# A change to a kernel

A Trainium2 kernel in raw Bass. Each change is traced through the code before it is run; then its result is given, and at the end why.

## The inputs

From the reference program:

~~~python
D_MODEL = 1024
BATCH = 1
SEQ = 512
DEPTH = 1
CTX_LEN = 256
GRID_W = 64
CHUNK = 64
EPS = 1e-6
GLA_HEADS = 4
GLA_DK = 64
GLA_DV = 128
GLA_INNER = GLA_HEADS * GLA_DV
GLA_RANK = 16
GLA_GATE_NORM = 16.0
SSD_HEADS = 8
SSD_P = 64
SSD_N = 64
SSD_GROUPS = 2
SSD_INNER = SSD_HEADS * SSD_P
SSD_CONV_DIM = SSD_INNER + 2 * SSD_GROUPS * SSD_N
CONV_K = 3
D_MIX = GLA_INNER + SSD_INNER
D_FF = -(-8 * D_MODEL // (3 * 256)) * 256
PROJ_SIZES = (GLA_HEADS * GLA_DK, GLA_HEADS * GLA_DK, GLA_INNER, GLA_INNER, 2 * GLA_RANK,
              SSD_INNER, SSD_CONV_DIM, 2 * SSD_HEADS)
D_IN_PROJ = sum(PROJ_SIZES)
PROJ_SPLITS = tuple(int(s) for s in np.cumsum(PROJ_SIZES)[:-1])
DEPTH_2 = 2
N_BRANCH = 4
BRANCH_WIDTH = 256
HEAD_DIM = 64
N_HEADS = BRANCH_WIDTH // HEAD_DIM
MLA_Q_RANK = 256
MLA_KV_RANK = 128
MLA_NOPE_DIM = 64
MLA_ROPE_DIM = 32
MLA_V_DIM = BRANCH_WIDTH // N_HEADS
ROPE_BASE = 10000.0
CONV_CH = BRANCH_WIDTH
CONV_WIDTH = 31
FORGET_BIAS_INIT = 3.0
TOP_K = 2
def setup_inputs(seed=0):
    out = dict(first_inputs(seed))
    for name, value in second_inputs(seed + 1).items():
        if name != "x":
            out[name + "_2"] = value
    return out
def setup_inputs(seed=0):
    import zlib
    import numpy as np
    out = dict(_drawn_inputs(seed))
    spreads = {}
    factors = {'conv_b': 4.02,
     'gla_bg_f': 2.769,
     'gla_bg_b': 2.969,
     'b_gate_2': 8.0,
     'b_forget_2': 56.232,
     'mla_q_norm_2': 8.0,
     'mla_kv_norm_2': 8.0,
     'conv_b_2': 6.546,
     'conv_ln_g_2': 7.291,
     'conv_ln_b_2': 8.0,
     'b_router_group_2': 4.623,
     'b_router_expert_2': 6.121}
    for name, (base, spread) in spreads.items():
        noise = np.random.default_rng([zlib.crc32(name.encode()), seed]).standard_normal(out[name].shape)
        drawn = base * np.exp(spread * noise) if base else spread * noise
        out[name] = jnp.asarray(drawn.astype(out[name].dtype))
    for name, factor in factors.items():
        out[name] = (out[name] * factor).astype(out[name].dtype)
    return out
~~~

## The kernel

This version passes the check below. Parts that the changes do not touch are left out, as marked.

~~~python
from contextlib import ExitStack, contextmanager
import numpy as np
import concourse.bass as bass
from concourse import mybir
F32 = mybir.dt.float32
F32R = mybir.dt.float32r
I32 = mybir.dt.int32
U32 = mybir.dt.uint32
ALU = mybir.AluOpType
ACT = mybir.ActivationFunctionType
AX = mybir.AxisListType
P = 128
D = 1024
KD = D // P
LAT, CTX = 512, 256
LT, CT = LAT // P, CTX // P
NT = LT + CT
HB = 512
# ... lines 19 to 29 left out
LAYERS = 2
# ... lines 31 to 37 left out
NE, EF = 32, 256
GROUPS, PER_GROUP = 4, 8
CAP = 80
OVER = (2 * LAT - 1) // CAP
XBLK = NE + OVER
MORE = (LAT - 1) // CAP
NEG = -1.0e30
# ... lines 45 to 53 left out
def build(nc, t):
    with ExitStack() as ctx:
# ... lines 56 to 61 left out
        def S(name):
            table = ring_sems if name in RING else layer_sems if inside["now"] else block_sems
            if name not in table:
                spare = [s for n, s in block_sems.items() if n not in taken] if table is layer_sems else []
                if spare:
                    n = next(n for n in block_sems if n not in taken)
                    taken.add(n)
                    table[name] = block_sems[n]
                else:
                    table[name] = ctx.enter_context(nc.semaphore(name if table is not layer_sems else "layer_" + name))
            return table[name]
# ... lines 73 to 83 left out
        ps = ctx.enter_context(nc.psum_tensor("banks", [P, 8, HB], F32))
        x_res = sb("x_res", [P, LT, D])
# ... lines 86 to 93 left out
        ident_r = sb("ident", [P, P], F32R)
        ident = ident_r[:, :].bitcast(F32)
        u_le = sb("u_le", [P, P])
        u_ge = sb("u_ge", [P, P])
        u_lt = sb("u_lt", [P, P])
        n_gt = sb("n_gt", [P, P])
        ones = sb("ones", [P, P])
# ... lines 101 to 107 left out
        stat = sb("stat", [P, 64])
# ... lines 109 to 128 left out
        def mm(out, pairs):
            pairs = list(pairs)
            for i, (l, r) in enumerate(pairs):
                last = nc.tensor.matmul(out, l, r, start=(i == 0), stop=(i == len(pairs) - 1))
            return last
# ... lines 134 to 189 left out
        def A(at, *shape):
            return cut(at, *shape)[0]
        def A_r(at, *shape):
            return cut(at, *shape, of=arena_r)[0]
# ... lines 194 to 277 left out
        def consts_pool(pool):
            g = nc.gpsimd
            ident, causal = A(24000, P), A(24128, P)
# ... lines 281 to 440 left out
        def turn_pe(pe, name, src, tiles, need, bank0=0, nk=KD, nb=TURN_BANKS):
# ... lines 442 to 453 left out
        def turn_act(act, name, tiles, write, bank0=0, nk=KD):
# ... lines 455 to 469 left out
        def modulated(chunk):
            def write(k, t0, w, src):
                r = 48 if t0 >= LT else 0
                return nc.scalar.activation(hT[:, k, t0 * P:t0 * P + w], src, ACT.Identity,
                                            scale=cols[:, r + 8 * (chunk + 1) + k:r + 8 * (chunk + 1) + k + 1],
                                            bias=cols[:, r + 8 * chunk + k:r + 8 * chunk + k + 1])
# ... lines 476 to 481 left out
        tok_of = lambda i: slice(i * P, (i + 1) * P)
# ... lines 483 to 1049 left out
        def post_tile(dve, name, y, i_post, i):
# ... lines 1051 to 1057 left out
            V.tensor_tensor(x_res[:, i, :], x_res[:, i, :], y[:, i, :], ALU.add).then_inc(S(name + "_x"), 1)
        def out_act(act):
# ... lines 1060 to 1067 left out
            for i in range(LT):
# ... lines 1069 to 1077 left out
                nc.scalar.activation(stat[:, 20 + i:21 + i], stat[:, i:i + 1], ACT.Sqrt, bias=eps_a[:, :], scale=1.0 / D).then_inc(S("ffn_rms"), 1)
# ... lines 1079 to 1083 left out
        def out_dve(dve):
            V = nc.vector
            def hat(i):
# ... lines 1087 to 1089 left out
                V.tensor_scalar(xf_hat[:, i, :], x_res[:, i, :], stat[:, 24 + i:25 + i], None, ALU.mult).then_inc(S("ffn_hat"), 1)
            def parts(i):
                for b in range(2):
# ... lines 1093 to 1096 left out
                    V.tensor_tensor(hT_r[:, at, tok_of(i)], hT[:, at, tok_of(i)], up_x_all[:, at, tok_of(i)].bitcast(F32), ALU.subtract).then_inc(S("up_x_lo"), 1)
# ... lines 1098 to 1116 left out
        def up_pe(pe):
            pe.wait_ge(S("up_x_lo"), 2 * LT)
            for u in range(UP):
                for q in range(4):
                    pe.wait_ge(S("unit_lo"), 4 * u + q + 1)
                    for f in range(2):
# ... lines 1123 to 1125 left out
                        for m in range(2):
                            c0 = 256 * m + P * f
# ... lines 1128 to 1225 left out
        ln_row = A(4096, 2, D)
# ... lines 1227 to 1250 left out
        sb_mask = A_r(17980, P)
# ... lines 1252 to 1256 left out
        f_row = A_r(17468, LAT)
        f_pick = A_r(4608, H2, P)
        fox_p = A(16384, 2, LAT)
        fox_pt = [A(6144, LT, LAT), A(8192, LT, LAT)]
        px_hi = [A_r(1024 + LAT * k, LAT) for k in range(4)] + [A_r(19516 + LAT * k, LAT) for k in range(4)]
        px_lo = [A_r(3072 + LAT * k, LAT) for k in range(2)] + [A_r(20540 + LAT * k, LAT) for k in range(2, KD)]
        gx_hi = [A_r(20480 + LAT * k, LAT) for k in range(KD)]
        w_br = A(6144, 4, 2, D)
        merged = A(14336, KD, LAT)
        mg_hi = A_r(6144, KD, LAT)
        mg_lo = A_r(14336, KD, LAT)
        gate_s = A(18432, 2, LAT)
        yT_lo = A_r(0, 4, 2, LAT)
# ... lines 1270 to 1304 stand in the diff
        ove_f = A(7932, OVER)
        ove_i = A(7944, OVER).bitcast(I32)
        go_f = A(7956, 2)
        go_i = A(7958, 2).bitcast(I32)
# ... lines 1309 to 1322 stand in the diff
        xt_lo = hT_all_r[:, 4096:4096 + 2 * KD * CAP].rearrange("p (c k n) -> p c k n", c=2, k=KD)
        ew_hi = hT_all_r[:, 0:4096].rearrange("p (h s k n) -> p h s k n", h=2, s=2, k=4)
        e_sil = hT_all[0:CAP, 5376:5376 + 2 * EF].rearrange("p (c n) -> p c n", c=2)
        e_h = A(23624, 2, EF)[0:CAP]
        ht_hi = A_r(12040, 2, 2, CAP)
        ht_lo = A_r(24136, 2, 2, CAP)
        dn_hi = A_r(0, 2, D)
        dn_hi_last = hT_all_r[:, 0:2 * D].rearrange("p (f n) -> p f n", f=2)
        yb = A(12360, 2, D)[0:CAP]
        comb = A(14408, LT, 2, D)
        e_diag = A(22600, 2 * LT, P)
        rope = sb("rope", [P, 2, LT, RD])
        iota = sb("iota", [P, CAP])
        tok_f = sb("tok_f", [P, 2 * LT])
        seen_over = sb("seen_over", [P, 1])
        past = sb("past", [P, 2, MORE])
# ... lines 1339 to 1361 left out
        def yb_open_pool(pool):
            for c in range(2):
                nc.gpsimd.dma_start(y_rows[2 * LAT:2 * LAT + 1, 0:P], ident[0:1, :]).then_inc(S(f"yb_out{c}"), 16)
# ... lines 1365 to 1372 left out
        def rope_pe(pe):
            pe.wait_ge(S("pos_float"), 1)
            nc.tensor.transpose(ps[:, 6, 0:LT], pos_f[:, :], ident[0:LT, 0:LT]).then_inc(S("pos_acc"), 1)
# ... lines 1376 to 1398 left out
        def at_layer(name, lay):
            return t[name][bass.ds(lay, 1)]
        const_rows = ((0, "mla_q_norm_2", 2), (2, "mla_kv_norm_2", 1), (3, "b_gate_2", 32), (97, "conv_b_2", 2),
                      (99, "conv_ln_g_2", 2), (101, "conv_ln_b_2", 2))
        def layer_const_act(act, lay, j):
            if j < len(const_rows):
                r, name, n = const_rows[j]
                act.dma_start(rows_tmp[r:r + n, :], at_layer(name, lay).rearrange("a (k p) -> (a k) p", p=P)).then_inc(S("rows_in"), 16)
            elif j == len(const_rows):
                act.dma_start(rows_tmp[35:97, :], at_layer("conv_w_2", lay).rearrange("a w (k p) -> (a w k) p", p=P)).then_inc(S("rows_in"), 16)
            else:
                act.dma_start(f_bias[:, :], at_layer("b_forget_2", lay).broadcast_to([P, H2])).then_inc(S("rows_in"), 16)
# ... lines 1411 to 1421 left out
        def mla_pe(pe, R):
            def z0_tile(i):
                if i >= 2:
                    pe.wait_ge(S("z0_hat"), i - 1)
                mm(ps[:, 4 + i % 2, 0:420], [(hT[:, k, tok_of(i)], slot(N_Z0)[:, k, 0:420]) for k in range(KD)]).then_inc(S("z0_acc"), 1)
# ... lines 1427 to 1433 left out
            def uq_tile(i):
# ... lines 1435 to 1437 left out
                mm(ps[:, 2, 0:384], [(cq_t[:, k, tok_of(i)], slot(N_UQ)[:, k, 0:384]) for k in range(2)]).then_inc(S("uq_acc"), 1)
                mm(ps[:, 3, :], [(ckv_t[:, tok_of(i)], slot(N_UQ)[:, 2, :])]).then_inc(S("uq_acc"), 1)
# ... lines 1440 to 1456 left out
            nc.tensor.transpose(ps[:, 7, 0:103], rows_tmp[0:103, :], ident[0:103, 0:103]).then_inc(S("c2_acc"), 1)
# ... lines 1458 to 1475 left out
        def mla_act(act, lay):
            A_ = nc.scalar.activation
            def z0_root(i):
# ... lines 1479 to 1484 left out
                A_(stat[:, 8 + 2 * i:10 + 2 * i], stat[:, 2 * i:2 * i + 2], ACT.Sqrt, bias=eps_b[:, :]).then_inc(S("z0_rms"), 1)
# ... lines 1486 to 1500 left out
            def q_turned(i):
                act.wait_ge(S("mqk_acc"), 2 * i + 1)
                A_(mq_t[0:MD, :, tok_of(i)], ps[0:MD, 6, :].rearrange("p (h n) -> p h n", n=P), ACT.Copy).then_inc(S("mqk_qfree"), 1)
# ... lines 1504 to 1610 left out
        def soft_pe(pe, nm, q, k, v, p, pt, row=None):
# ... lines 1612 to 1812 left out
        def conv_mean_pe(pe):
            pe.wait_ge(S("f_row_out"), 2)
            mm(ps[:, SMALL_BANK, :], [(ones[:, :], c_acc[:, k, :]) for k in range(2)]).then_inc(S("cv_mean"), 1)
        def conv_var_pe(pe):
            pe.wait_ge(S("cv_sq"), 1)
            mm(ps[:, SMALL_BANK, :], [(ones[:, :], c_sq[:, k, :]) for k in range(2)]).then_inc(S("cv_var"), 1)
# ... lines 1819 to 1825 left out
        def conv_root_act(act):
# ... lines 1827 to 1829 left out
            nc.scalar.activation(c_rs, c_rs, ACT.Exp, scale=-0.5).then_inc(S("cv_std"), 1)
        def conv_hat_dve(dve):
            dve.wait_ge(S("cv_std"), 1)
            nc.vector.tensor_tensor(c_acc, c_acc, c_rs[:, None, :].to_broadcast([P, 2, LAT]), ALU.mult).then_inc(S("glu_hat"), 1)
        def conv_silu_act(act):
            act.wait_ge(S("glu_hat"), 1)
            for k in range(2):
                nc.scalar.activation(yT[:, 2, k, :], c_acc[:, k, :], ACT.Silu, scale=c2[:, 99 + k:100 + k],
                                     bias=c2[:, 101 + k:102 + k])
# ... lines 1839 to 1846 left out
        def fsum_dve(dve):
            dve.wait_ge(S("f_row_out"), 1)
            nc.vector.scalar_tensor_tensor(f_row[F_LOW:F_ROWS, :], ps[0:H2, SMALL_BANK, :], -1.0, f_row[0:H2, :].bitcast(F32), ALU.mult, ALU.subtract).then_inc(S("f_row_out"), 1)
# ... lines 1850 to 1857 left out
        def sb_pe(pe):
            def logits(s):
                r, k, q0 = sb_step(s)
                if s >= 2:
                    pe.wait_ge(S("sb_own"), s - 1)
                for e in range(2):
                    bank = ps[:, sb_bank(s) + e, :]
                    nc.tensor.matmul(bank[:, q0:LAT], s_k[:, r, tok_of(k)], s_q[:, 2 * r + e, q0:LAT], start=True, stop=False)
                    last = nc.tensor.matmul(bank[:, q0:q0 + P], ident_r[:, :], sb_mask, start=False, stop=True)
                last.then_inc(S("sb_z"), 1)
# ... lines 1868 to 1908 left out
        def sb_act(act):
            A_ = nc.scalar.activation
            nc.scalar.preload_act_table_set(EXP_LN)
            for s in range(SB_STEPS + 1):
                if s < SB_STEPS:
# ... lines 1914 to 1922 left out
                    A_(tt, tt, ACT.Ln, bias=one_c[:, :]).then_inc(S("sb_ln"), 1)
                if s:
# ... lines 1925 to 1927 left out
                    A_(a, a, ACT.Exp).then_inc(S("sb_exp"), 1)
# ... lines 1929 to 1937 left out
        def sb_dve(dve):
            V = nc.vector
            for s in range(SB_STEPS):
# ... lines 1941 to 1948 left out
                V.scalar_tensor_tensor(a, sb_z(s, q0), 0.0, sb_t[:, s % 2, :, q0:LAT], ALU.min, ALU.subtract).then_inc(S("sb_own"), 1)
# ... lines 1950 to 1965 left out
        def gate_sp(sp, lay, R):
            w = at_layer("w_in_2", lay).rearrange("a (k p) n -> p (a k) n", p=P)
            for j in range(8):
                n, c0 = N_GT + j, 2468 + j * HB
                load(sp, n, R, [(slot(n)[:, 0:4, :], w[:, 0:4, c0:c0 + HB]), (slot(n)[:, 4:8, :], w[:, 4:8, c0:c0 + HB])])
            wo = at_layer("w_o_2", lay).rearrange("a (k p) n -> p (a k) n", p=P)
            for j in range(2):
                n, c0 = N_WO + j, j * HB
                load(sp, n, R, [(slot(n)[:, 0:4, :], wo[:, 0:4, c0:c0 + HB]), (slot(n)[:, 4:8, :], wo[:, 4:8, c0:c0 + HB])])
        def gate_pe(pe, R):
            for j in range(8):
                br, half = divmod(j, 2)
                n = N_GT + j
                for q in range(4):
# ... lines 1980 to 1982 left out
                    for d in range(4):
# ... lines 1984 to 1989 left out
                        if q == 3:
                            if d == 0:
                                pe.wait_ge(S("br_lo"), branch_at(j) + 1)
                            c0 = half * HB + d * P
                            mm3(ps[:, 4 + d, :], [(wb_hi[:, k, d * P:(d + 1) * P], w_br_lo[:, br, k, c0:c0 + P], yb_hi[:, k, :], yT_lo[:, br, k, :])
# ... lines 1995 to 2000 left out
            for q in range(4):
                pe.wait_ge(S("mg_lo"), 2 * q + 2)
                pe.wait_ge(S("unit_lo"), U_GT + 32 + q + 1)
                for i in range(LT):
                    last = mm3(ps[:, i, :], [(mg_hi[:, k, tok_of(i)], mg_lo[:, k, tok_of(i)], hi_cols(q, e, 0, HB), slot_lo(N_WO)[:, k, :])
                                             for e, k in enumerate((2 * q, 2 * q + 1))], q == 0, q == 3)
                    if q == 3:
# ... lines 2008 to 2014 stand in the diff
                if i == 0:
                    pe.wait_ge(S("unit_lo"), U_GT + 36 + q + 1)
# ... lines 2017 to 2022 stand in the diff
        U_GT = 4 * len(pj_jobs)
        def gate_run(c, split, merged_part, branch_parts):
            if c:
                split(c, 1)
# ... lines 2027 to 2042 left out
        def gate_act(act, lay, R):
# ... lines 2044 to 2048 left out
            for br in range(4):
                act.dma_start(w_br[:, br, :, :], at_layer("w_branch_2", lay)[:, br, :, :].rearrange("a (k p) n -> p (a k) n", p=P)).then_inc(S("wbr_in"), 16)
# ... lines 2051 to 2061 left out
            for j in range(8):
# ... lines 2063 to 2065 left out
                for d in range(4):
# ... lines 2067 to 2071 left out
                    nc.scalar.activation(gate_s[:, g % 2, :], ps[:, d, :], ACT.Sigmoid, bias=c2[:, col:col + 1]).then_inc(S("gt_sig"), 1)
# ... lines 2073 to 2080 left out
        def gate_dve(dve):
# ... lines 2082 to 2090 left out
            def branch_parts(j):
                if j % 2 == 0:
                    dve.wait_ge(S("br_hi"), branch_at(j))
                    V.tensor_tensor(yT_lo[:, j // 2, :, :], yT[:, j // 2, :, :], yb_hi.bitcast(F32), ALU.subtract).then_inc(S("br_lo"), 1)
                dve.wait_ge(S("br_hi"), branch_at(j) + 1)
                V.tensor_tensor(wb_cols(w_br_lo, j), wb_cols(w_br, j), wb_hi.bitcast(F32), ALU.subtract).then_inc(S("br_lo"), 1)
# ... lines 2097 to 2111 left out
            for q in range(4):
                dve.wait_ge(S("unit_hi"), U_GT + 36 + q + 1)
                V.tensor_tensor(wo_unit(ring_r, q), wo_unit(ring, q), wo_hi[:, q, :, :].bitcast(F32), ALU.subtract).then_inc(S("unit_lo"), 1)
# ... lines 2115 to 2120 left out
        def wo_tile_dve(dve, i):
            dve.wait_ge(S("wo_acc"), LT + i + 1)
            x = x_res[:, i, HB:D]
            nc.vector.scalar_tensor_tensor(x, x, ALPHA, ps[:, 4 + i % 2, :], ALU.mult, ALU.add).then_inc(S("wo_free"), 1)
            dve.drain()
            ln_stats(dve, "ln1", i, (1,))
        def ln_load(act, lay, which):
            act.dma_start(ln_row[:, 0, :], at_layer(which + "_g_2", lay).broadcast_to([P, D])).then_inc(S(which + "_in"), 16)
            act.dma_start(ln_row[:, 1, :], at_layer(which + "_b_2", lay).broadcast_to([P, D])).then_inc(S(which + "_in"), 16)
        def ln2_act(act):
            def turned(i):
                act.dma_start(t["out"][0][tok_of(i), :], x_res[:, i, :]).then_inc(S("out_done"), 16)
                x_turn_act(act, "x_turn", i, 4 + 2 * (i % 2))
            for i in range(LT):
                act.wait_ge(S("ln2_var"), i + 1)
                nc.scalar.activation(stat[:, i:i + 1], mv[:, i, 1:2], ACT.Sqrt, bias=eps_b[:, :]).then_inc(S("ln2_std"), 1)
# ... lines 2137 to 2140 left out
            turned(LT - 1)
        def ln_stats(dve, which, i, halves):
            V = nc.vector
            for j in halves:
                V.bn_stats(bn[:, i, j, :], x_res[:, i, j * HB:(j + 1) * HB])
# ... lines 2146 to 2152 stand in the diff
            V.reciprocal(stat[:, 8 + i:9 + i], stat[:, i:i + 1])
            if i == 0:
# ... lines 2155 to 2353 stand in the diff
            pool.wait_ge(S("rows_out"), LT * 16)
        def ex_up(b):
            return N_EX + max(2 * b - 1, 0)
        def ex_down(b):
            return N_EX + min(2 * b + 2, 2 * NE - 1)
# ... lines 2359 to 2368 left out
        def over_blocks(eng):
            eng.wait_ge(S("over_ready"), 1)
            return eng.value_load(go_i[0:1, 0:1], min_val=0, max_val=OVER)
        def overflows(eng):
            return eng.If(over_blocks(eng) > 0)
        def experts_sp(sp, lay, R):
# ... lines 2375 to 2405 left out
            with sp.If(n_over > 0):
# ... lines 2407 to 2413 left out
                sp.wait_ge(S("ov_dn"), OVER + 1)
# ... lines 2415 to 2429 left out
        def experts_pe(pe, lay, R):
# ... lines 2431 to 2461 left out
                pe.wait_ge(S("ex_ht"), b + 1)
                pe.wait_ge(S("ex_yb"), b + 1)
                rows_out(c, ex_down(n)).then_inc(S("ex_dn"), 1)
            def first():
                turn_x(0, 0, 0)
# ... lines 2467 to 2472 stand in the diff
                down(b - 1, 1 - c, n - 1)
                turn_h(b, c)
            def last():
                b = NE - 1
                up(b, 1, b)
# ... lines 2478 to 2483 left out
            def overflow_pe():
                with overflows(pe):
                    pe.wait_ge(S("ex_yb"), NE + 1)
                    with pe.Fori(0, OVER, 1) as k:
# ... lines 2488 to 2521 left out
        def experts_act(act, lay, R):
# ... lines 2523 to 2586 left out
            with overflows(act):
# ... lines 2588 to 2603 left out
                act.wait_ge(S("ov_free"), OVER + 1)
# ... lines 2605 to 2608 left out
        def experts_dve(dve, lay):
# ... lines 2610 to 2617 left out
            def down_lo(n, hi=dn_hi):
                return V.tensor_tensor(dn_rows(ring_r, n), dn_rows(ring, n), hi.bitcast(F32), ALU.subtract)
            def hidden_lo(c):
                flat_ = lambda x: x[:, c, :, :].rearrange("p a n -> p (a n)")
                return V.tensor_tensor(flat_(ht_lo), ps[:, 6, 0:2 * CAP], flat_(ht_hi).bitcast(F32), ALU.subtract)
# ... lines 2623 to 2633 left out
                down_lo(ex_down(n)).then_inc(S("ex_dl"), 1)
            def h_lo(b, c):
                dve.wait_ge(S("ex_hh"), b + 1)
                hidden_lo(c).then_inc(S("ex_ht"), 1)
            def first():
# ... lines 2639 to 2653 stand in the diff
                mult(b, c)
                x_lo(b + 1, 1 - c)
                w_lo(b + 1, n + 1, 1)
                h_lo(b, c)
            def last():
# ... lines 2659 to 2665 left out
            with overflows(dve):
                with dve.Fori(0, OVER, 1) as k:
# ... lines 2668 to 2678 left out
        def experts_pool(pool, lay, done):
# ... lines 2680 to 2712 left out
            with overflows(pool):
                before = pool.value_load(go_i[0:1, 1:2], min_val=0, max_val=LAYERS - 1) * (16 * OVER)
# ... lines 2715 to 2717 left out
                with pool.Fori(0, OVER, 1) as k:
# ... lines 2719 to 2721 left out
                    pool.wait_ge(S("ov_in"), before + 16 * k + 16)
# ... lines 2723 to 2725 left out
                    pool.wait_ge(S("ov_out"), before + 16 * k + 16)
# ... lines 2727 to 2945 left out
~~~

## The check

Each version is built for the chip and then run in the instruction-level simulator with its race detector on. The run must end, and the outputs must be finite and agree with the reference within bounds. A version can fail by a data race, a semaphore race, a deadlock, NaN or inf, wrong values, a read of memory that it has not written, or a refusal by the build. The simulator fills memory that was never written with NaN and refuses most reads of bytes that still belong to an earlier tile.

## Change 1, to the kernel above

~~~diff
--- before.py
+++ after.py
@@ -1270,35 +1270,36 @@
         yb_hi = A_r(19456, 2, LAT)
         wb_hi = A_r(4096, 2, HB)
         w_br_lo = A_r(6144, 4, 2, D)
-        w_rt = A(10240, KD, 36)
-        b_rt = A(10528, 2)
-        lgT = A(10532, LAT)
-        lg = A(6468, LT, 36)
-        gp8 = A(11044, LT, 8)
-        over_t = A(11080, MORE, NE)
-        past_t = A(11300, 2 * LT, MORE)
+        w_rt = A(3480, KD, 40)
+        b_row = A(3800, 40)
+        lg = A(2048, LT, 40)
+        over_t = A(6468, MORE, NE)
+        past_t = A(6660, 2 * LT, MORE)
         wo_hi = A_r(20480, 4, 2, HB)
-        gmx = A(6644, LT, 8)
-        gix = A(6676, LT * 8).bitcast(U32).rearrange("p (a b) -> p a b", a=LT)
-        emx = A(6708, LT, 8)
-        eix = A(6740, LT * 8).bitcast(U32).rearrange("p (a b) -> p a b", a=LT)
+        gmx = A(2208, LT, 8)
+        gix = A(2240, LT * 8).bitcast(U32).rearrange("p (a b) -> p a b", a=LT)
+        emx = A(2272, LT, 8)
+        eix = A(2304, LT * 8).bitcast(U32).rearrange("p (a b) -> p a b", a=LT)
+        gidx = A(2336, LT)
+        g_out = A(2340, LT, 4)
+        inside_g = A(2356, LT, NE)
+        eid = A(2484, LT, 2)
+        oh = A(2492, LT, 2, NE)
+        ohs_r = A_r(2748, LT, NE)
+        rt_t = A(2876, 2 * LT, NE)
+        r_ = A(3132, 2 * LT)
+        before_r = A_r(3140, P)
+        ones_r = A_r(3268, P)
+        slot_rank = A(3396, CAP)
+        floor_c = A(3476, 1)
+        dump_c = A(3477, 1)
         gex = A(6772, LT, 4)
-        gohm = A(6788, LT, 4)
-        gsel = A(6804, LT, 4, 8)
-        ing = A(6932, LT, 8)
         grp_p = A(6964, LT)
-        gidx = A(6968, LT)
         e_w = A(6972, 2, LT)
-        eid = A(6980, 2, LT)
-        oh = A(6988, 2, LT, NE)
-        ohs = A(7244, LT, NE)
-        rank = A(7372, LT, NE)
         cnt = A(7500, NE)
         over_n = A(7532, NE)
         over_end = A(7564, NE)
         over_at = A(7596, NE)
-        rt_t = A(7628, 2 * LT, NE)
-        r_ = A(7884, 2 * LT)
         o_ = A(7892, 2 * LT)
         q_ = A(7900, 2 * LT)
         b_ = A(7908, 2 * LT)
@@ -1309,14 +1310,14 @@
         ove_t = A(7960, OVER, NE)
         tok_tab = A(8344, XBLK).bitcast(I32)[0:CAP, :]
         row_tab = A(11720, XBLK).bitcast(I32)[0:CAP, :]
-        tab_f = A(11764, XBLK)[0:CAP, :]
-        tab_t = A(11808, XBLK)[0:CAP, :]
+        tok_f32 = A(11764, XBLK)[0:CAP, :]
+        row_f32 = A(11808, XBLK)[0:CAP, :]
+        row_fix = A(11854, XBLK)[0:CAP, :]
         tok_cur = [A(8388, 1).bitcast(I32)[0:CAP, :], A(8389, 1).bitcast(I32)[0:CAP, :]]
-        tab_0 = A(11854, XBLK)[0:1, :]
         row_cur = [A(11852, 1).bitcast(I32)[0:CAP, :], A(11853, 1).bitcast(I32)[0:CAP, :]]
-        pl_oh = A(18432, 2 * LT, CAP)
-        bl_oh = A(19072, 2 * LT, XBLK)
-        slot_rank = A(19424, CAP)
+        pl_oh = A_r(18432, 2 * LT, CAP)
+        bl_oh = A_r(19072, 2 * LT, 2, NE)
+        bl_over = A_r(19584, 2 * LT, 2, OVER)
         xg = A(8392, 2, D)[0:CAP]
         hT_all, hT_all_r = (m[:, :, :].rearrange("p k n -> p (k n)") for m in (hT, hT_r))
         xt_hi = A_r(10440, 2, KD, CAP)
@@ -2008,7 +2009,7 @@
                         last.then_inc(S("wo_acc"), 1)
                 if q < 3:
                     last.then_inc(S("unit_used"), 1)
-        def wo_tile_pe(pe, i):
+        def wo_tile_pe(pe, i, between=None):
             if i >= 2:
                 pe.wait_ge(S("wo_free"), i - 1)
             for q in range(4):
@@ -2017,6 +2018,8 @@
                 last = mm3(ps[:, 4 + i % 2, :], [(mg_hi[:, k, tok_of(i)], mg_lo[:, k, tok_of(i)], wo_hi[:, q, e, :], slot_lo(N_WO + 1)[:, k, :])
                                                  for e, k in enumerate((2 * q, 2 * q + 1))], q == 0, q == 3,
                            ("chunk_free",) if i + q == 0 else ())
+                if q == 1 and between:
+                    between()
             last.then_inc(S("wo_acc"), 1)
             if i == LT - 1:
                 pe.drain().then_inc(S("chunk_free"), 1)
@@ -2146,7 +2149,7 @@
             if halves[-1] == 1:
                 dve.drain()
                 V.bn_aggr(mv[:, i, :], bn[:, i, :, :]).then_inc(S(which + "_var"), 1)
-        def ln_tile(dve, which, i):
+        def ln_tile(dve, which, i, parts=1):
             V = nc.vector
             x = x_res[:, i, :]
             dve.wait_ge(S(which + "_std"), i + 1)
@@ -2155,199 +2158,225 @@
                 dve.wait_ge(S(which + "_in"), 32)
             V.scalar_tensor_tensor(x, x, mv[:, i, 0:1], ln_row[:, 0, :], ALU.subtract, ALU.mult)
             dve.drain()
-            V.scalar_tensor_tensor(x, x, stat[:, 8 + i:9 + i], ln_row[:, 1, :], ALU.mult, ALU.add).then_inc(S(which + "_rows"), 1)
+            for a in range(parts):
+                c = slice(a * D // parts, (a + 1) * D // parts)
+                V.scalar_tensor_tensor(x[:, c], x[:, c], stat[:, 8 + i:9 + i], ln_row[:, 1, c], ALU.mult, ALU.add).then_inc(S(which + "_rows"), 1)
         def route_load(act, lay):
             act.dma_start(w_rt[:, :, 0:4], at_layer("w_router_group_2", lay).rearrange("a (k p) n -> p (a k) n", p=P)).then_inc(S("wrt_in"), 16)
-            act.dma_start(w_rt[:, :, 4:36], at_layer("w_router_expert_2", lay).rearrange("a (k p) n -> p (a k) n", p=P)).then_inc(S("wrt_in"), 16)
-            act.dma_start(b_rt[0:4, 0:1], at_layer("b_router_group_2", lay).rearrange("a n -> n a")).then_inc(S("wrt_in"), 16)
-            act.dma_start(b_rt[4:36, 0:1], at_layer("b_router_expert_2", lay).rearrange("a n -> n a")).then_inc(S("wrt_in"), 16)
+            act.dma_start(w_rt[:, :, 8:40], at_layer("w_router_expert_2", lay).rearrange("a (k p) n -> p (a k) n", p=P)).then_inc(S("wrt_in"), 16)
+            act.dma_start(b_row[:, 0:4], at_layer("b_router_group_2", lay).broadcast_to([P, GROUPS])).then_inc(S("wrt_in"), 16)
+            act.dma_start(b_row[:, 8:40], at_layer("b_router_expert_2", lay).broadcast_to([P, NE])).then_inc(S("wrt_in"), 16)
         def route_act(act, lay):
             A_ = nc.scalar.activation
-            def shifted(i):
-                act.wait_ge(S("lg_tok"), i + 1)
-                A_(lgT[0:36, tok_of(i)], ps[0:36, 6 + i % 2, 0:P], ACT.Identity, bias=b_rt[0:36, 0:1]).then_inc(S("lg_bias"), 1)
-            act.wait_ge(S("wrt_in"), 4 * 16)
             for i in range(LT):
                 act.wait_ge(S("ln1_var"), i + 1)
                 A_(stat[:, i:i + 1], mv[:, i, 1:2], ACT.Sqrt, bias=eps_b[:, :]).then_inc(S("ln1_std"), 1)
-                act.wait_ge(S("ln1_rows"), i + 1)
+                for h in range(2):
+                    act.wait_ge(S("m_turned"), 2 * i + h + 1)
+                    A_(hT[:, 4 * h:4 * h + 4, tok_of(i)], ps[:, 2 * (i % 2) + h, :].rearrange("p (k n) -> p k n", n=P), ACT.Copy).then_inc(S("m_copied"), 1)
+                act.wait_ge(S("ln1_rows"), 2 * i + 2)
                 act.dma_start(x_rows[i * P:(i + 1) * P, :], x_res[:, i, :]).then_inc(S("rows_out"), 16)
-                act.wait_ge(S("m_turned"), i + 1)
-                A_(hT[:, :, tok_of(i)], ps[:, 2 * (i % 2):2 * (i % 2) + 2, :].rearrange("p a (b n) -> p (a b) n", n=P), ACT.Copy).then_inc(S("m_copied"), 1)
-                if i:
-                    shifted(i - 1)
-            shifted(LT - 1)
             ln_load(act, lay, "ln2")
             act.wait_ge(S("lg_shift"), 1)
-            A_(gex, gex, ACT.Exp).then_inc(S("lg_exp"), 1)
-            act.wait_ge(S("e_diff"), 1)
-            A_(e_w[:, 1, :], e_w[:, 1, :], ACT.Exp).then_inc(S("e_exp"), 1)
+            A_(gex, gex, ACT.Exp)
+            A_(e_w[:, 1, :], e_w[:, 1, :], ACT.Exp).then_inc(S("ex_gates"), 1)
         def route_pe(pe):
             def turn_tile(i):
-                pe.wait_ge(S("ln1_rows"), i + 1)
                 pe.wait_ge(S("wo_half"), LT)
-                if i >= 2:
-                    pe.wait_ge(S("m_copied"), i - 1)
-                for k in range(KD):
-                    last = nc.tensor.transpose(ps[:, 2 * (i % 2) + k // 4, (k % 4) * P:(k % 4 + 1) * P], x_res[:, i, k * P:(k + 1) * P], ident[:, :])
-                last.then_inc(S("m_turned"), 1)
+                for h in range(2):
+                    pe.wait_ge(S("ln1_rows"), 2 * i + h + 1)
+                    if i >= 2:
+                        pe.wait_ge(S("m_copied"), 2 * i + h - 3)
+                    for k in range(4 * h, 4 * h + 4):
+                        last = nc.tensor.transpose(ps[:, 2 * (i % 2) + h, (k % 4) * P:(k % 4 + 1) * P], x_res[:, i, k * P:(k + 1) * P], ident[:, :])
+                    last.then_inc(S("m_turned"), 1)
             def logits(i):
                 if i == 0:
                     pe.wait_ge(S("wrt_in"), 4 * 16)
-                pe.wait_ge(S("m_copied"), i + 1)
-                mm(ps[0:36, 6 + i % 2, 0:P], [(w_rt[:, k, :], hT[:, k, tok_of(i)]) for k in range(KD)]).then_inc(S("lg_tok"), 1)
-            def back(i):
-                pe.wait_ge(S("lg_bias"), i + 1)
-                return nc.tensor.transpose(ps[:, 4, 64 * i:64 * i + 36], lgT[0:36, tok_of(i)], ident[0:36, 0:36])
+                    pe.wait_ge(S("wrt_zero"), 1)
+                if i >= 2:
+                    pe.wait_ge(S("lg_read"), i - 1)
+                for k in range(KD):
+                    if k % 4 == 0:
+                        pe.wait_ge(S("m_copied"), 2 * i + k // 4 + 1)
+                    last = nc.tensor.matmul(ps[:, 6 + i % 2, 0:40], hT[:, k, tok_of(i)], w_rt[:, k, :], start=(k == 0), stop=(k == KD - 1))
+                last.then_inc(S("lg_acc"), 1)
             for i in range(LT):
-                wo_tile_pe(pe, i)
+                wo_tile_pe(pe, i, (lambda: logits(i - 2)) if i >= 2 else None)
                 if i:
                     turn_tile(i - 1)
-                if i >= 2:
-                    logits(i - 2)
             logits(LT - 2)
-            pe.wait_ge(S("wo_free"), LT - 1)
-            back(0)
-            back(1)
             turn_tile(LT - 1)
-            back(2)
             logits(LT - 1)
-            back(LT - 1).then_inc(S("lg_acc"), 1)
-            pe.wait_ge(S("chosen"), 1)
-            def count(c0, c1, before, tiles, start=False, stop=False):
-                return nc.tensor.matmul(ps[:, 3, c0:c1], before[:, :], ohs[:, tiles, :].rearrange("p t n -> p (t n)"), start=start, stop=stop)
-            for m in range(LT):
-                count(NE * (m + 1), NE * (LT + 1), ones, slice(0, LT - m), start=(m == 0))
-            count(NE, NE * LT, u_lt, slice(1, LT))
-            count(0, NE, u_lt, slice(0, 1), stop=True).then_inc(S("rank_acc"), 1)
+            def count(c0, c1, which, tiles, start=False, stop=False):
+                return nc.tensor.matmul(ps[:, 5, c0:c1], which, tiles, start=start, stop=stop)
+            pe.wait_ge(S("wo_free"), LT)
+            pe.wait_ge(S("chosen"), 2)
+            for s in range(LT - 1):
+                count(NE * (s + 1), NE * (LT + 1), ones_r, ohs_r[:, s:s + 1, :].to_broadcast([P, LT - s, NE]), start=(s == 0))
+            count(0, NE, before_r, ohs_r[:, 0, :])
+            count(NE, NE * (LT - 1), before_r, ohs_r[:, 1:LT - 1, :])
+            pe.wait_ge(S("chosen"), 3)
+            count(NE * LT, NE * (LT + 1), ones_r, ohs_r[:, LT - 1, :])
+            count(NE * (LT - 1), NE * LT, before_r, ohs_r[:, LT - 1, :], stop=True).then_inc(S("rank_acc"), 1)
             pe.wait_ge(S("placed"), 1)
-            mm(ps[0:CAP, 6, 0:XBLK], [(pl_oh[:, j, :], bl_oh[:, j, :]) for j in range(2 * LT)]).then_inc(S("tab_acc"), 1)
+            for j in range(2 * LT):
+                last = nc.tensor.matmul(ps[0:CAP, 4, 0:2 * NE], pl_oh[:, j, :], bl_oh[:, j, :, :].rearrange("p a n -> p (a n)"),
+                                        start=(j == 0), stop=(j == 2 * LT - 1))
+            last.then_inc(S("tab_acc"), 1)
+        def token_of(a, b, n):
+            return tok_f[:, None, a:b].to_broadcast([P, 2, b - a]).rearrange("p j t -> p t j")[:, :, :, None].to_broadcast([P, b - a, 2, n])
+        def row_of(a, b, n):
+            return tok_f[:, :].rearrange("p (j t) -> p t j", j=2)[:, a:b, :][:, :, :, None].to_broadcast([P, b - a, 2, n])
+        def by_tile(v):
+            return v.rearrange("p (t j) -> p t j", t=LT)
+        def chosen_dve(dve, a, b):
+            V = nc.vector
+            dr = dve.drain
+            for i in range(a, b):
+                dve.wait_ge(S("lg_acc"), i + 1)
+                V.tensor_tensor(lg[:, i, :], ps[:, 6 + i % 2, 0:40], b_row, ALU.add).then_inc(S("lg_read"), 1)
+            dr()
+            for i in range(a, b):
+                V.max(gmx[:, i, :], lg[:, i, 0:8])
+            dr()
+            for i in range(a, b):
+                V.max_index(gix[:, i, :], gmx[:, i, :], lg[:, i, 0:8])
+            dr()
+            V.tensor_copy(gidx[:, a:b], gix[:, a:b, 0])
+            dr()
+            V.tensor_tensor(g_out[:, a:b, :], iota[:, None, 0:GROUPS].to_broadcast([P, b - a, GROUPS]), gidx[:, a:b, None].to_broadcast([P, b - a, GROUPS]), ALU.not_equal)
+            dr()
+            for i in range(a, b):
+                V.scalar_tensor_tensor(inside_g[:, i, :].rearrange("p (g e) -> p g e", g=GROUPS), g_out[:, i, :, None].to_broadcast([P, GROUPS, PER_GROUP]), NEG,
+                                       lg[:, i, 8:40].rearrange("p (g e) -> p g e", g=GROUPS), ALU.mult, ALU.add)
+            dr()
+            for i in range(a, b):
+                V.max(emx[:, i, :], inside_g[:, i, :])
+            dr()
+            for i in range(a, b):
+                V.max_index(eix[:, i, :], emx[:, i, :], inside_g[:, i, :])
+            dr()
+            V.tensor_copy(eid[:, a:b, :], eix[:, a:b, 0:2])
+            dr()
+            V.tensor_tensor(oh[:, a:b, :, :], iota[:, None, None, 0:NE].to_broadcast([P, b - a, 2, NE]), eid[:, a:b, :][:, :, :, None].to_broadcast([P, b - a, 2, NE]), ALU.is_equal)
+            dr()
+            V.tensor_tensor(ohs_r[:, a:b, :], oh[:, a:b, 0, :], oh[:, a:b, 1, :], ALU.add).then_inc(S("chosen"), 1)
+            bl = bl_oh[:, 2 * a:2 * b, :, :].rearrange("p (t j) c n -> p t j c n", j=2)
+            V.tensor_tensor(bl[:, :, :, 0, :], oh[:, a:b, :, :], token_of(a, b, NE), ALU.mult)
+            V.tensor_tensor(bl[:, :, :, 1, :], oh[:, a:b, :, :], row_of(a, b, NE), ALU.mult)
+        def tables(dve, tok, row, c0, c1):
+            V = nc.vector
+            V.tensor_scalar(tok_f32[:, c0:c1], tok, -1.0, floor_c[0:CAP, :], ALU.add, ALU.max)
+            dve.drain()
+            V.tensor_copy(tok_tab[:, c0:c1], tok_f32[:, c0:c1])
+            dve.drain().then_inc(S("tabbed" if c0 == 0 else "ov_tabbed"), 1)
+            V.tensor_scalar(row_f32[:, c0:c1], row, -1.0, None, ALU.add)
+            dve.drain()
+            V.tensor_scalar(row_fix[:, c0:c1], row_f32[:, c0:c1], 0.0, dump_c[0:CAP, :], ALU.is_lt, ALU.mult)
+            dve.drain()
+            V.tensor_tensor(row_f32[:, c0:c1], row_f32[:, c0:c1], row_fix[:, c0:c1], ALU.add)
+            dve.drain()
+            V.tensor_copy(row_tab[:, c0:c1], row_f32[:, c0:c1])
         def route_dve(dve):
             V = nc.vector
             dr = dve.drain
-            V.memset(gp8, NEG)
+            V.memset(w_rt[:, :, 4:8], 0.0)
+            V.memset(b_row[:, 4:8], NEG)
+            V.tensor_scalar(floor_c, tok_f[:, 0:1], 1.5, -1.0, ALU.is_lt, ALU.add)
+            V.tensor_scalar(dump_c, tok_f[:, 0:1], 1.5, 2.0 * LAT + 1.0, ALU.is_lt, ALU.mult)
+            V.tensor_copy(before_r, u_lt[:, :])
+            V.tensor_copy(ones_r, ones[:, :])
+            dr().then_inc(S("wrt_zero"), 1)
             wo_tile_dve(dve, 0)
             for i in range(1, LT):
-                ln_tile(dve, "ln1", i - 1)
+                ln_tile(dve, "ln1", i - 1, 2)
+                if i == LT - 1:
+                    dve.wait_ge(S("wrt_in"), 4 * 16)
+                    chosen_dve(dve, 0, 1)
                 wo_tile_dve(dve, i)
-            ln_tile(dve, "ln1", LT - 1)
-            dr()
-            dve.wait_ge(S("lg_acc"), 1)
-            lg_ps = ps[:, 4, 0:256].rearrange("p (t n) -> p t n", t=LT)
-            V.tensor_copy(gp8[:, :, 0:4], lg_ps[:, :, 0:4])
-            V.tensor_copy(lg, lg_ps[:, :, 0:36])
-            dr()
-            for i in range(LT):
-                V.max(gmx[:, i, :], gp8[:, i, :])
-            dr()
-            for i in range(LT):
-                V.max_index(gix[:, i, :], gmx[:, i, :], gp8[:, i, :])
-            V.tensor_tensor(gex, lg[:, :, 0:4], gmx[:, :, 0:1].to_broadcast([P, LT, 4]), ALU.subtract).then_inc(S("lg_shift"), 1)
-            dve.wait_ge(S("lg_exp"), 1)
-            V.tensor_reduce(grp_p, gex, AX.X, ALU.add)
-            dr()
-            V.tensor_copy(gidx, gix[:, :, 0])
-            V.reciprocal(grp_p, grp_p)
-            dr()
-            V.tensor_tensor(gohm, iota[:, None, 0:4].to_broadcast([P, LT, 4]), gidx[:, :, None].to_broadcast([P, LT, 4]), ALU.is_equal)
-            dr()
-            V.tensor_tensor(gsel, lg[:, :, 4:36].rearrange("p t (g e) -> p t g e", g=GROUPS),
-                            gohm[:, :, :, None].to_broadcast([P, LT, GROUPS, PER_GROUP]), ALU.mult)
-            dr()
-            V.tensor_reduce(ing, gsel.rearrange("p t g e -> p t e g"), AX.X, ALU.add)
-            dr()
-            for i in range(LT):
-                V.max(emx[:, i, :], ing[:, i, :])
-            dr()
-            for i in range(LT):
-                V.max_index(eix[:, i, :], emx[:, i, :], ing[:, i, :])
-            V.tensor_tensor(e_w[:, 1, :], emx[:, :, 1], emx[:, :, 0], ALU.subtract).then_inc(S("e_diff"), 1)
-            dve.wait_ge(S("e_exp"), 1)
-            V.tensor_scalar(e_w[:, 0, :], e_w[:, 1, :], 1.0, None, ALU.add)
-            for j in range(2):
-                V.tensor_copy(eid[:, j, :], eix[:, :, j])
-            dr()
-            V.reciprocal(e_w[:, 0, :], e_w[:, 0, :])
-            for j in range(2):
-                V.scalar_tensor_tensor(eid[:, j, :], gidx, float(PER_GROUP), eid[:, j, :], ALU.mult, ALU.add)
-            dr()
-            V.tensor_tensor(e_w[:, 0, :], e_w[:, 0, :], grp_p, ALU.mult)
-            for j in range(2):
-                V.tensor_tensor(oh[:, j, :, :], iota[:, None, 0:NE].to_broadcast([P, LT, NE]), eid[:, j, :][:, :, None].to_broadcast([P, LT, NE]), ALU.is_equal)
-            dr()
-            V.tensor_tensor(e_w[:, 1, :], e_w[:, 1, :], e_w[:, 0, :], ALU.mult)
-            V.tensor_tensor(ohs, oh[:, 0, :, :], oh[:, 1, :, :], ALU.add)
-            dr().then_inc(S("chosen"), 1)
+            ln_tile(dve, "ln1", LT - 1, 2)
+            chosen_dve(dve, 1, LT - 1)
+            dve.wait_ge(S("slots_in"), 1)
+            chosen_dve(dve, LT - 1, LT)
+            V.tensor_tensor(gex, lg[:, :, 0:4], gmx[:, :, 0:1].to_broadcast([P, LT, 4]), ALU.subtract)
+            V.tensor_tensor(e_w[:, 1, :], emx[:, :, 1], emx[:, :, 0], ALU.subtract)
+            dr().then_inc(S("lg_shift"), 1)
             dve.wait_ge(S("rank_acc"), 1)
-            V.tensor_copy(rank, ps[:, 3, 0:128].rearrange("p (t n) -> p t n", t=LT))
-            V.tensor_copy(cnt, ps[:, 3, 128:160])
-            dr()
-            V.tensor_tensor(over_t, cnt[:, None, :].to_broadcast([P, MORE, NE]), past[:, 0, :][:, :, None].to_broadcast([P, MORE, NE]), ALU.is_gt)
-            dr()
-            V.tensor_reduce(over_n, over_t.rearrange("p m e -> p e m"), AX.X, ALU.add)
-            dr()
-            V.tensor_tensor_scan(over_end, ones[:, 0:NE], over_n, 0.0, ALU.mult, ALU.add)
-            dr()
-            V.tensor_tensor(over_at, over_end, over_n, ALU.subtract)
-            ohf = oh.rearrange("p j t e -> p j (t e)")
-            tf = rt_t.rearrange("p (j t) e -> p j (t e)", j=2)
-            V.tensor_tensor(tf, ohf, rank.rearrange("p t e -> p (t e)")[:, None, :].to_broadcast([P, 2, LT * NE]), ALU.mult)
+            V.tensor_tensor(rt_t.rearrange("p (t j) e -> p t j e", j=2), oh,
+                            ps[:, 5, 0:NE * LT].rearrange("p (t n) -> p t n", t=LT)[:, :, None, :].to_broadcast([P, LT, 2, NE]), ALU.mult)
             dr()
             V.tensor_reduce(r_, rt_t, AX.X, ALU.add)
             dr()
-            V.tensor_tensor(rt_t, oh.rearrange("p j t e -> p (j t) e"), over_at[:, None, :].to_broadcast([P, 2 * LT, NE]), ALU.mult)
+            V.tensor_tensor(pl_oh, slot_rank[:, None, :].to_broadcast([P, 2 * LT, CAP]), r_[:, :, None].to_broadcast([P, 2 * LT, CAP]), ALU.is_equal)
+            dr().then_inc(S("placed"), 1)
+            V.tensor_copy(cnt, ps[:, 5, NE * LT:NE * (LT + 1)])
+            dve.wait_ge(S("tab_acc"), 1)
+            tables(dve, ps[0:CAP, 4, 0:NE], ps[0:CAP, 4, NE:2 * NE], 0, NE)
+        def gates_dve(dve):
+            V = nc.vector
+            dr = dve.drain
+            dve.wait_ge(S("ex_gates"), 1)
+            V.tensor_reduce(grp_p, gex, AX.X, ALU.add)
+            V.tensor_scalar(e_w[:, 0, :], e_w[:, 1, :], 1.0, None, ALU.add)
+            dr()
+            V.tensor_tensor(e_w[:, 0, :], e_w[:, 0, :], grp_p, ALU.mult)
+            dr()
+            V.reciprocal(e_w[:, 0, :], e_w[:, 0, :])
+            dr()
+            V.tensor_tensor(e_w[:, 1, :], e_w[:, 1, :], e_w[:, 0, :], ALU.mult)
+            dr()
+        def over_dve(dve):
+            V = nc.vector
+            dr = dve.drain
+            V.tensor_tensor(over_t, cnt[:, None, :].to_broadcast([P, MORE, NE]), past[:, 0, :][:, :, None].to_broadcast([P, MORE, NE]), ALU.is_gt)
+            V.tensor_tensor(past_t, r_[:, :, None].to_broadcast([P, 2 * LT, MORE]), past[:, 1, :][:, None, :].to_broadcast([P, 2 * LT, MORE]), ALU.is_gt)
+            dr()
+            V.tensor_reduce(over_n, over_t.rearrange("p m e -> p e m"), AX.X, ALU.add)
+            V.tensor_reduce(q_, past_t, AX.X, ALU.add)
+            dr()
+            V.tensor_tensor_scan(over_end, ones[:, 0:NE], over_n, 0.0, ALU.mult, ALU.add)
+            V.tensor_scalar(b_, q_, 0.5, None, ALU.is_gt)
+            V.scalar_tensor_tensor(r_, q_, -float(CAP), r_, ALU.mult, ALU.add)
+            dr()
+            V.tensor_tensor(over_at, over_end, over_n, ALU.subtract)
+            V.tensor_tensor(ove_t, over_end[:, None, :].to_broadcast([P, OVER, NE]), iota[:, 0:OVER][:, :, None].to_broadcast([P, OVER, NE]), ALU.is_le)
+            V.tensor_tensor(pl_oh, slot_rank[:, None, :].to_broadcast([P, 2 * LT, CAP]), r_[:, :, None].to_broadcast([P, 2 * LT, CAP]), ALU.is_equal)
+            dr()
+            V.tensor_tensor(rt_t, oh.rearrange("p t j e -> p (t j) e"), over_at[:, None, :].to_broadcast([P, 2 * LT, NE]), ALU.mult)
+            V.tensor_reduce(ove_f, ove_t, AX.X, ALU.add)
             dr()
             V.tensor_reduce(o_, rt_t, AX.X, ALU.add)
-            V.tensor_tensor(past_t, r_[:, :, None].to_broadcast([P, 2 * LT, MORE]), past[:, 1, :][:, None, :].to_broadcast([P, 2 * LT, MORE]), ALU.is_gt)
-            dr()
-            ef = eid.rearrange("p j t -> p (j t)")
-            V.tensor_reduce(q_, past_t, AX.X, ALU.add)
-            V.tensor_scalar(o_, o_, float(NE - 1), None, ALU.add)
-            dr()
-            V.tensor_scalar(b_, q_, 0.5, None, ALU.is_gt)
-            V.tensor_tensor(o_, o_, q_, ALU.add)
-            V.scalar_tensor_tensor(r_, q_, -float(CAP), r_, ALU.mult, ALU.add)
-            dr()
-            V.tensor_tensor(o_, o_, ef, ALU.subtract)
-            dr()
-            V.tensor_tensor(o_, o_, b_, ALU.mult)
-            dr()
-            V.tensor_tensor(b_, o_, ef, ALU.add)
-            dr()
-            V.tensor_tensor(bl_oh, iota[:, None, 0:XBLK].to_broadcast([P, 2 * LT, XBLK]), b_[:, :, None].to_broadcast([P, 2 * LT, XBLK]), ALU.is_equal)
-            dve.wait_ge(S("slots_in"), 1)
-            V.tensor_tensor(pl_oh, slot_rank[:, None, :].to_broadcast([P, 2 * LT, CAP]), r_[:, :, None].to_broadcast([P, 2 * LT, CAP]), ALU.is_equal)
-            dr()
-            V.tensor_tensor(bl_oh, bl_oh, tok_f[:, :, None].to_broadcast([P, 2 * LT, XBLK]), ALU.mult)
-            dr().then_inc(S("placed"), 1)
-            V.tensor_tensor(ove_t, over_end[:, None, :].to_broadcast([P, OVER, NE]), iota[:, 0:OVER][:, :, None].to_broadcast([P, OVER, NE]), ALU.is_le)
-            dr()
-            V.tensor_reduce(ove_f, ove_t, AX.X, ALU.add)
-            dr()
             V.tensor_scalar(ove_f, ove_f, float(NE - 1), None, ALU.min)
             dr()
+            V.tensor_tensor(o_, o_, q_, ALU.add)
             V.tensor_copy(ove_i, ove_f)
             V.tensor_copy(go_f[:, 0:1], over_end[:, NE - 1:NE])
             V.tensor_copy(go_f[:, 1:2], seen_over[:, :])
             dr()
+            V.tensor_tensor(o_, o_, b_, ALU.mult)
             V.tensor_copy(go_i, go_f)
             V.scalar_tensor_tensor(seen_over[:, :], go_f[:, 0:1], 0.5, seen_over[:, :], ALU.is_gt, ALU.add)
-            dr().then_inc(S("over_ready"), 1)
-            dve.wait_ge(S("tab_acc"), 1)
-            V.tensor_scalar(tab_f, ps[0:CAP, 6, 0:XBLK], -1.0, None, ALU.add)
             dr()
-            V.tensor_scalar(tab_t, tab_f, LAT - 0.5, -float(LAT), ALU.is_gt, ALU.mult)
-            V.tensor_scalar(tab_0, tab_f[0:1, :], 0.0, 2.0 * LAT + 1.0, ALU.is_lt, ALU.mult)
+            V.tensor_tensor(rt_t[:, :, 0:OVER], iota[:, None, 1:OVER + 1].to_broadcast([P, 2 * LT, OVER]), o_[:, :, None].to_broadcast([P, 2 * LT, OVER]), ALU.is_equal)
             dr()
-            V.tensor_tensor(tab_t, tab_t, tab_f, ALU.add)
-            dr()
-            V.tensor_scalar(tab_t[0:1, :], tab_t[0:1, :], 0.0, None, ALU.max)
-            V.tensor_tensor(tab_f[0:1, :], tab_f[0:1, :], tab_0, ALU.add)
-            dr()
-            V.tensor_copy(tok_tab, tab_t)
-            V.tensor_copy(row_tab, tab_f)
+            hit = rt_t[:, :, 0:OVER].rearrange("p (t j) n -> p t j n", j=2)
+            bl = bl_over.rearrange("p (t j) c n -> p t j c n", j=2)
+            V.tensor_tensor(bl[:, :, :, 0, :], hit, token_of(0, LT, OVER), ALU.mult)
+            V.tensor_tensor(bl[:, :, :, 1, :], hit, row_of(0, LT, OVER), ALU.mult)
+            dr().then_inc(S("ov_placed"), 1)
+        def over_pe(pe):
+            pe.wait_ge(S("ov_placed"), 1)
+            for j in range(2 * LT):
+                last = nc.tensor.matmul(ps[0:CAP, 7, 0:2 * OVER], pl_oh[:, j, :], bl_over[:, j, :, :].rearrange("p a n -> p (a n)"),
+                                        start=(j == 0), stop=(j == 2 * LT - 1))
+            last.then_inc(S("ov_tab"), 1)
+        def over_tables_dve(dve):
+            dve.wait_ge(S("ov_tab"), 1)
+            tables(dve, ps[0:CAP, 7, 0:OVER], ps[0:CAP, 7, OVER:2 * OVER], NE, XBLK)
+            dve.drain().then_inc(S("over_ready"), 1)
         def route_pool(pool):
-            pool.wait_ge(S("chosen"), 1)
+            pool.wait_ge(S("wo_free"), LT)
             nc.gpsimd.iota(slot_rank, pattern=[[1, 16], [16, CAP // 16]], base=0, channel_multiplier=0, allow_small_or_imprecise_dtypes=True).then_inc(S("slots_in"), 1)
             nc.gpsimd.memset(xg, 0.0)
             pool.drain()
@@ -2467,6 +2496,7 @@
                 up(0, 0, 0)
                 turn_x(1, 1, 0)
                 turn_h(0, 0)
+                over_pe(pe)
             def body(b, c, n, it):
                 up(b, c, n)
                 turn_x(1 - c, n + 1, it)
@@ -2639,15 +2669,18 @@
                 for h in range(2):
                     w_lo(0, 0, h)
                 x_lo(0, 0)
+                gates_dve(dve)
                 for j in range(2):
                     for i in range(LT):
                         V.tensor_scalar(e_diag[:, j * LT + i, :], ident[:, :], e_w[:, j, i:i + 1], None, ALU.mult)
                 dve.drain().then_inc(S("diag_full"), 1)
+                over_dve(dve)
                 w_lo(1, 1, 0)
                 mult(0, 0)
                 x_lo(1, 1)
                 w_lo(1, 1, 1)
                 h_lo(0, 0)
+                over_tables_dve(dve)
             def body(b, c, n, it):
                 d_lo(b - 1, n - 1)
                 w_lo(b + 1, n + 1, 0)
~~~

### Trace

1. Hunks in order.
- Layout: router buffers move to 2048..3840. `lgT`, `gp8` and `rank` go; `before_r`, `ones_r`, `floor_c`, `dump_c`, `bl_over` and `row_fix` come. `pl_oh` and `bl_oh` become F32R.
- `wo_tile_pe` gains `between`, called after q=1.
- `ln_tile` gains `parts`, so `ln1_rows` counts 2 per tile.
- Routing: new orientation of the logits (banks 6/7), ranks in bank 5, tables in bank 4. Semaphores `wrt_zero`, `lg_read`, `ex_gates`, `tabbed`, `ov_tabbed`, `ov_placed`, `ov_tab`. `over_ready` is raised later.
- `route_pool` waits `wo_free` >= LT instead of `chosen`.
- `experts_pe` and `experts_dve` `first()` take the gate and overflow work; overflow tables use bank 7.

2. Layout sums. `lg` 2048..2208, `gmx` to 2240, `gix` 2272, `emx` 2304, `eix` 2336, `gidx` 2340, `g_out` 2356, `inside_g` 2484, `eid` 2492, `oh` 2748, `ohs_r` 2876, `rt_t` 3132, `r_` 3140, `before_r` 3268, `ones_r` 3396, `slot_rank` 3476, constants 3476 and 3477, `w_rt` 3480..3800, `b_row` to 3840. None overlap. With OVER=12, MORE=6, XBLK=44: `over_t` 6468..6660, `past_t` to 6708, `bl_oh` 19072..19584, `bl_over` to 19776, `row_fix` 11854..11898 below `ht_hi` at 12040.

3. Do the new places hold live data? 2048..4096 is branches 2 and 3 of `yT_lo`, read by PE up to j=7. DVE's opening memsets come after `gate_dve`, whose merge uses those products. The call of `route_load` is left out. Its old target, 10240, was branch 2 of `w_br_lo`, free one branch earlier, so a call before j=7 ended would race. `ln_row` covers `wb_hi` at 4096, so the ln1 load on the same queue also has to come after j=7, which suggests that point. Open but small. During the experts, `dn_hi` ends at 2048 and `xt_hi` starts at 10440. `over_t` left 11080 for 6468, which keeps it clear of `xt_hi`.

4. `wo_tile_pe`/logits by hand. PE order: wo0, wo1, turn0, wo2 with logits0, turn1, wo3 with logits1, turn2, logits2, turn3, logits3. DVE: wo0, ln0, wo1, ln1, wo2, ln2, chosen(0,1), wo3, ln3, chosen(1,3), chosen(3,4). logits0 needs `m_copied` 1 and 2, from turn0, from `ln1_rows` 1 and 2. chosen(0,1) needs `lg_acc` 1, issued in wo2, before PE needs any later DVE result. logits2 waits `lg_read` 1, logits3 `lg_read` 2 (read of tile 1, the previous user of bank 7). Tile 2's turns wait `m_copied` 1 and 2; tile 3's, 3 and 4: the right half-banks. No cycle. Logits start a group in bank 6 or 7 while wo accumulates in 4 or 5; a `first_mm` clears only its own bank, as the PSUM page of the Trainium skill has it.

5. ACT: for i=0 it roots, waits `m_turned` 1 and 2 (turn0, after wo1; wo1 has no `wo_free` wait), copies, then waits `ln1_rows` 2. For i=3 it waits 8, so `ln_load` of ln2 follows the last read of `ln_row`. Both halves of `ln_tile` count. Closed.

6. Padding columns: `w_rt[:, :, 4:8]` is 0 and `b_row[:, 4:8]` NEG, so columns 4..7 give -1e30. `wrt_zero` sits on a drain after these and after `before_r` and `ones_r`; PE waits for it in logits(0). The DMAs write columns 0:4 and 8:40, disjoint bytes; DVE waits `wrt_in` 64 before reading `b_row`. Nothing unwritten is read.

7. Rank counts, bank 5. s=0 starts on 32..160; s=1 adds to 64..160; s=2 to 96..160. `before_r` on tile 0 goes to 0..32, whose bits are clear, so it overwrites. Tiles 1 and 2 add to 32..96. After `chosen` 3, tile 3 adds to 128..160 and 96..128. Tile t therefore holds all earlier tiles plus earlier rows of its own, and 128..160 the total. PE waits `wo_free` LT first, so wo tile 3 has left bank 5. Is a three-dimensional moving operand against a flat output legal? Counts match (128, 96, 64 columns, 64, 32) and the partition dimension is dim 0; the Trainium skill does not say how the builder compares shapes. Residual.

8. Choice. Inside the group `g_out` is 0, so `inside_g` equals the logit; elsewhere -1e30. `max_index` yields absolute expert numbers, matching dropped `gidx`*8. Drains separate every dependent DVE pair. Gate: reciprocal of (1+e)*sum, then times e: the same algebra as before.

9. Tables. `oh`, `r_`, `pl_oh` and `bl_oh` all run in (t j) order. `token_of` uses columns 0..LT of `tok_f`, `row_of` column j*LT+t. Are the integers exact in F32R? The old mapping subtracts 512 above 511.5, so values reach about 1024, few significant bits; each output is one nonzero product. An empty slot at partition 0 gives token max(-1,0)=0 and row -1+1025=1024; elsewhere -1: same as the old code. The PSUM operand is the only PSUM input of the `rt_t` product.

10. `tabbed` is raised before the row half of bank 4 is read. Who could overwrite it? The first `up` needs `w_lo`, which DVE issues later; `turn_x` follows the gather, and its banks are left out. The old code printed no signal after its table copies, and no waiter of `tabbed` is printed here. `row_tab` reaches its use through later DVE results feeding `ex_yb`.

11. Overflow. `past_t` reads the original `r_`, then a drain, then `r_` loses q*CAP. `o_` = (`over_at`+q)*b; compared with iota 1..12 it gives block n = `over_at`+q-1, as before. `pl_oh` is rewritten only after DVE waited `tab_acc`, so PE's reads have ended. `ov_placed` follows a drain.

12. Deadlock in `first()`? PE: up, turn_x, turn_h(0,0), then `over_pe`. DVE raises `ov_placed` before `mult(0,0)`, and waits `ov_tab` after `h_lo(0,0)`. Acyclic. `over_ready` comes at the end of DVE's `first()`. PE, ACT, DVE and Pool call `overflows` after the expert loop; SP's `n_over` load is in left-out lines, just ahead of `sp.If(n_over > 0)` or earlier. If it stood before the first weight loads it would hang; nothing printed shows that.

13. Bank 7: `hidden_lo` uses 6; two banks for turned rows, two for up and two for down would leave 7 free. Those lines are left out. DVE's later `first()` work runs before its read, with no printed writer of bank 7.

14. Pool: `wo_free` LT means the last wo matmul is read, so `mg_hi` is dead under `xg` (8392..10440) and `yT_lo` under `slot_rank`. DVE waits `slots_in` before comparing. Closed.

15. No printed line fails. The riskiest access is bank 7 and the late `over_ready`, ordered by `ov_tab` and by the final `dve.drain().then_inc(S("over_ready"), 1)`. A hang through SP's early wait, or a race through `route_load` or a bank, ranks next. Forecast: a pass.

Verdict before the run: it passes the check (chance of passing: 69 in 100).

### Result

The version passed the check.

## Why change 1 passed

A near version failed with a data race:

~~~text
RaceCondition: Single-core race (core 0)
READ(arena) without proper synchronization with prior op WRITE(arena) which is Pool instruction #64, but this READ is only synchronized with Pool instructions through #62.
Prior Instruction I-16925 :  PL Memset out=[dt.float32@arena_set+8392:[[25000, 80], [1, 2048]]] mode=Const constant=0 
Current Instruction I-6469 :  PE Matmult wait:S[mix_acc]>=5 out=[dt.float32@banks_set+3072:[[4096, 128], [1, 40]]] in=[dt.float32@arena_set+10240:[[25000, 128], [1, 40]], dt.float32@hT_set+256:[[6144, 128], [1, 128]]] start_tensor_calc=True stop_tensor_calc=False tile_size=(128, 128) tile_position=(0, 0) 
~~~

From that version to this one:

~~~diff
--- before.py
+++ after.py
@@ -1271,6 +1271,6 @@
         wb_hi = A_r(4096, 2, HB)
         w_br_lo = A_r(6144, 4, 2, D)
-        w_rt = A(10240, KD, 40)
-        b_row = A(10560, 40)
+        w_rt = A(3480, KD, 40)
+        b_row = A(3800, 40)
         lg = A(2048, LT, 40)
         over_t = A(6468, MORE, NE)
@@ -2215,5 +2215,6 @@
             for s in range(LT - 1):
                 count(NE * (s + 1), NE * (LT + 1), ones_r, ohs_r[:, s:s + 1, :].to_broadcast([P, LT - s, NE]), start=(s == 0))
-            count(0, NE * (LT - 1), before_r, ohs_r[:, 0:LT - 1, :])
+            count(0, NE, before_r, ohs_r[:, 0, :])
+            count(NE, NE * (LT - 1), before_r, ohs_r[:, 1:LT - 1, :])
             pe.wait_ge(S("chosen"), 3)
             count(NE * LT, NE * (LT + 1), ones_r, ohs_r[:, LT - 1, :])
~~~

Change 1 lets `route_pool` start earlier: `pool.wait_ge(S("chosen"), 1)` becomes `pool.wait_ge(S("wo_free"), LT)`. The memset of `xg` writes 8392..10440. `wo_free` at LT shows that the wo matmuls are done, and with them `logits(0)` and `logits(1)`, which PE issues inside wo tiles 2 and 3, but nothing about the last two tiles' logits: on PE, `logits(LT - 2)` and `logits(LT - 1)` come after the last `wo_tile_pe`. What keeps this right is `w_rt = A(3480, KD, 40)`, which lies outside `xg`.

The near version had `w_rt = A(10240, KD, 40)`, so its first 200 columns were inside `xg`. Its message names the pair: the Pool memset at 8392, and a PE matmul reading 40 columns at 10240. `hT` +256 is tile 2, output +3072 is bank 6, and the start flag is set, so this is the k = 0 matmul of `logits(2)`. Its wait for 5 matches `m_copied` at 2*2+0+1; the message prints the semaphore as `mix_acc`, which fits `S` handing a layer name a spare block semaphore.

In the kernel before the change `w_rt` also stood at 10240, but Pool waited on `chosen`, which DVE raised after `lg_acc`, hence after every logits matmul. The rule, from the code and message: a write on one engine and a read on another of the same bytes need a semaphore path. The count split was not run alone; the message does not concern it.

On a chip. No chip run of this version is shown, and a pass in the simulator leaves that open.

The trace in hindsight. Step 14 is where the case turned, and it closed too much on too little. Its "`mg_hi` is dead under `xg` (8392..10440)" does not cover the top of the range: `mg_hi` is 6144..10240, so the last 200 columns of `xg` are not its bytes. Those columns are where `w_rt` stood before the change, and the trace never tied the move to Pool's earlier wait. Step 2's sums do show `w_rt` at 3480..3800, clear of `xg`. Step 15 therefore names bank 7 and `over_ready` instead of this access. Steps 3, 10, 12 and 13 rested on left-out lines; the pass settles in the simulator the doubts over `route_load`, `tabbed`, SP's load and bank 7, and the build accepted step 7's operand shapes.

To carry over. When a wait before a buffer-clearing write is replaced by an earlier one, list every reader of the cleared byte range that the old wait covered, and check each is either moved out of the range or ordered by the new wait.
